# Rework of the first layer's convolution and SiLU stage: padded staging buffers removed, elementwise work moved from GpSimd to VectorE, group tails overlapped with the next group

A Trainium2 kernel in raw Bass, reviewed for correctness before it was run.

## The reference

~~~python
import math
import jax, jax.numpy as jnp
from jax import lax
import numpy as np
D_MODEL = 1024
BATCH = 1
SEQ = 512
DEPTH = 2
CHUNK = 64
N_MIXERS = 2
N_SSD_LAYERS = (DEPTH + 1) // 2
N_SWA_LAYERS = DEPTH // 2
EPS = 1e-6
D_FF = 4 * D_MODEL
SSD_HEAD_DIM = 64
SSD_INNER = (3 * D_MODEL) // 2
SSD_HEADS = SSD_INNER // SSD_HEAD_DIM
SSD_GROUPS = 4
SSD_STATE = 128
SSD_CONV = 4
SSD_GN = SSD_GROUPS * SSD_STATE
SSD_CONV_DIM = SSD_INNER + 2 * SSD_GN
SSD_IN = SSD_INNER + SSD_CONV_DIM + SSD_HEADS
SWA_HEAD_DIM = 64
SWA_Q_HEADS = D_MODEL // SWA_HEAD_DIM
SWA_KV_HEADS = 4
SWA_WINDOW = 128
SWA_WINDOW_CHUNKS = SWA_WINDOW // CHUNK
SWA_Q_WIDTH = SWA_Q_HEADS * SWA_HEAD_DIM
SWA_KV_WIDTH = SWA_KV_HEADS * SWA_HEAD_DIM
SWA_IN = SWA_Q_WIDTH + 2 * SWA_KV_WIDTH
MEM_TOKENS = 256
MEM_HEADS = 4
MEM_HEAD_DIM = 128
MEM_WIDTH = MEM_HEADS * MEM_HEAD_DIM
REL_BUCKETS = 32
REL_MAX_DIST = 128
kernel_name = "hybrid_ssd_swa_sink_memxattn_trunk"
def rmsnorm(x, g):
    xf = x.astype(jnp.float32)
    y = xf * lax.rsqrt(jnp.mean(xf * xf, axis=-1, keepdims=True) + EPS)
    return (y * g.astype(jnp.float32)).astype(x.dtype)
def causal_depthwise_conv(x, w, b):
    k = w.shape[0]
    c = x.shape[-1]
    y = lax.conv_general_dilated(x, w[:, None, :].astype(x.dtype), window_strides=(1,),
                                 padding=[(k - 1, 0)],
                                 dimension_numbers=("NWC", "WIO", "NWC"),
                                 feature_group_count=c)
    return y + b.astype(x.dtype)
def ssd_chunked_scan(xh, dt, A, Bm, Cm):
    b, s = xh.shape[:2]
    nc = s // CHUNK
    r = SSD_HEADS // SSD_GROUPS
    f32 = jnp.float32
    X = (xh.astype(f32) * dt[..., None]).reshape(b, nc, CHUNK, SSD_GROUPS, r, SSD_HEAD_DIM)
    dA = (dt * A).reshape(b, nc, CHUNK, SSD_GROUPS, r)
    Bc = Bm.astype(f32).reshape(b, nc, CHUNK, SSD_GROUPS, SSD_STATE)
    Cc = Cm.astype(f32).reshape(b, nc, CHUNK, SSD_GROUPS, SSD_STATE)
    cs = jnp.cumsum(dA, axis=2)
    causal = jnp.tril(jnp.ones((CHUNK, CHUNK), dtype=bool))[None, None, :, :, None, None]
    seg = cs[:, :, :, None] - cs[:, :, None, :]
    Lmat = jnp.exp(jnp.where(causal, seg, -jnp.inf))
    CB = jnp.einsum("bclgn,bcsgn->bclsg", Cc, Bc)
    y_diag = jnp.einsum("bclsgr,bcsgrp->bclgrp", CB[..., None] * Lmat, X)
    decay_states = jnp.exp(cs[:, :, -1:] - cs)
    states = jnp.einsum("bclgn,bclgrp->bcgrpn", Bc, X * decay_states[..., None])
    chunk_decay = jnp.exp(cs[:, :, -1])
    def step(h, inp):
        dec, st = inp
        return dec[..., None, None] * h + st, h
    h0 = jnp.zeros((b, SSD_GROUPS, r, SSD_HEAD_DIM, SSD_STATE), f32)
    _, prev = lax.scan(step, h0, (jnp.moveaxis(chunk_decay, 1, 0), jnp.moveaxis(states, 1, 0)))
    prev = jnp.moveaxis(prev, 0, 1)
    y_off = jnp.einsum("bclgn,bcgrpn->bclgrp", Cc, prev) * jnp.exp(cs)[..., None]
    return (y_diag + y_off).reshape(b, s, SSD_HEADS, SSD_HEAD_DIM)
def ssd_mixer(zxbcdt, conv_w, conv_b, dt_bias, A_log, D_skip, gate_norm):
    b, s = zxbcdt.shape[:2]
    z = zxbcdt[..., :SSD_INNER]
    xBC = zxbcdt[..., SSD_INNER:SSD_INNER + SSD_CONV_DIM]
    dt_raw = zxbcdt[..., SSD_INNER + SSD_CONV_DIM:]
    xBC = jax.nn.silu(causal_depthwise_conv(xBC, conv_w, conv_b))
    xh = xBC[..., :SSD_INNER].reshape(b, s, SSD_HEADS, SSD_HEAD_DIM)
    Bm = xBC[..., SSD_INNER:SSD_INNER + SSD_GN].reshape(b, s, SSD_GROUPS, SSD_STATE)
    Cm = xBC[..., SSD_INNER + SSD_GN:].reshape(b, s, SSD_GROUPS, SSD_STATE)
    dt = jax.nn.softplus((dt_raw + dt_bias).astype(jnp.float32))
    A = -jnp.exp(A_log.astype(jnp.float32))
    y = ssd_chunked_scan(xh, dt, A, Bm, Cm)
    y = y + D_skip.astype(jnp.float32)[:, None] * xh.astype(jnp.float32)
    y = y.reshape(b, s, SSD_INNER) * jax.nn.silu(z.astype(jnp.float32))
    yg = y.reshape(b, s, SSD_GROUPS, SSD_INNER // SSD_GROUPS)
    yg = yg * lax.rsqrt(jnp.mean(yg * yg, axis=-1, keepdims=True) + EPS)
    y = yg.reshape(b, s, SSD_INNER) * gate_norm.astype(jnp.float32)
    return y.astype(zxbcdt.dtype)
def t5_bucket(rel):
    nb = REL_BUCKETS // 2
    max_exact = nb // 2
    base = jnp.where(rel > 0, nb, 0)
    n = jnp.abs(rel)
    large = max_exact + (jnp.log(jnp.maximum(n, 1).astype(jnp.float32) / max_exact)
                         / math.log(REL_MAX_DIST / max_exact) * (nb - max_exact)).astype(jnp.int32)
    large = jnp.minimum(large, nb - 1)
    return base + jnp.where(n < max_exact, n, large)
def swa_sink_attention(q, k, v, sinks, rel_bias):
    b, s = q.shape[:2]
    nc = s // CHUNK
    g = SWA_Q_HEADS // SWA_KV_HEADS
    band = SWA_WINDOW_CHUNKS * CHUNK
    pad = band - CHUNK
    qb = q.reshape(b, nc, CHUNK, SWA_KV_HEADS, g, SWA_HEAD_DIM)
    kp = jnp.pad(k, ((0, 0), (pad, 0), (0, 0), (0, 0)))
    vp = jnp.pad(v, ((0, 0), (pad, 0), (0, 0), (0, 0)))
    kb = jnp.concatenate([kp[:, w * CHUNK:w * CHUNK + s].reshape(b, nc, CHUNK, SWA_KV_HEADS, SWA_HEAD_DIM)
                          for w in range(SWA_WINDOW_CHUNKS)], axis=2)
    vb = jnp.concatenate([vp[:, w * CHUNK:w * CHUNK + s].reshape(b, nc, CHUNK, SWA_KV_HEADS, SWA_HEAD_DIM)
                          for w in range(SWA_WINDOW_CHUNKS)], axis=2)
    scores = jnp.einsum("bcqkgd,bcjkd->bkgcqj", qb, kb,
                        preferred_element_type=jnp.float32) * (SWA_HEAD_DIM ** -0.5)
    qi = jnp.arange(CHUNK)[:, None]
    kj = jnp.arange(band)[None, :]
    bucket = t5_bucket((kj - pad) - qi)
    bias = jnp.transpose(rel_bias.astype(jnp.float32)[bucket], (2, 0, 1))
    scores = scores + bias.reshape(SWA_KV_HEADS, g, CHUNK, band)[None, :, :, None]
    key_pos = jnp.arange(nc)[:, None] * CHUNK - pad + jnp.arange(band)[None, :]
    valid = (key_pos >= 0)[None, None, None, :, None, :]
    scores = jnp.where(valid, scores, -jnp.inf)
    sink = sinks.astype(jnp.float32).reshape(1, SWA_KV_HEADS, g, 1, 1, 1)
    m = jnp.maximum(jnp.max(scores, axis=-1, keepdims=True), sink)
    p = jnp.exp(scores - m)
    denom = jnp.sum(p, axis=-1, keepdims=True) + jnp.exp(sink - m)
    p = (p / denom).astype(v.dtype)
    out = jnp.einsum("bkgcqj,bcjkd->bcqkgd", p, vb)
    return out.reshape(b, s, SWA_Q_WIDTH)
def memory_cross_attention(q_flat, mem_kv):
    b, s = q_flat.shape[:2]
    q = q_flat.reshape(b, s, MEM_HEADS, MEM_HEAD_DIM)
    mk = mem_kv[..., :MEM_WIDTH].reshape(b, -1, MEM_HEADS, MEM_HEAD_DIM)
    mv = mem_kv[..., MEM_WIDTH:].reshape(b, -1, MEM_HEADS, MEM_HEAD_DIM)
    sc = jnp.einsum("bshd,bmhd->bhsm", q, mk, preferred_element_type=jnp.float32) * (MEM_HEAD_DIM ** -0.5)
    p = jax.nn.softmax(sc, axis=-1).astype(mv.dtype)
    return jnp.einsum("bhsm,bmhd->bshd", p, mv).reshape(b, s, MEM_WIDTH)
def squared_relu_mlp(u, w_up, w_down):
    return jnp.square(jax.nn.relu(u @ w_up)) @ w_down
def setup_inputs(seed: int = 0) -> dict:
    key = jax.random.key(seed)
    ks = jax.random.split(key, 32)
    f32 = jnp.float32
    def nrm(k, shape, scale):
        return jax.random.normal(k, shape, f32) * scale
    def gain(k, shape):
        return 1.0 + 0.02 * jax.random.normal(k, shape, f32)
    dt0 = jnp.exp(jax.random.uniform(ks[5], (N_SSD_LAYERS, SSD_HEADS), f32,
                                     math.log(1e-3), math.log(1e-1)))
    return {
        "x": nrm(ks[0], (BATCH, SEQ, D_MODEL), 1.0),
        "mem": nrm(ks[1], (BATCH, MEM_TOKENS, D_MODEL), 1.0),
        "ssd_w_in": nrm(ks[2], (N_SSD_LAYERS, D_MODEL, SSD_IN + MEM_WIDTH), D_MODEL ** -0.5),
        "ssd_conv_w": nrm(ks[3], (N_SSD_LAYERS, SSD_CONV, SSD_CONV_DIM), SSD_CONV ** -0.5),
        "ssd_conv_b": nrm(ks[4], (N_SSD_LAYERS, SSD_CONV_DIM), 0.02),
        "ssd_dt_bias": dt0 + jnp.log(-jnp.expm1(-dt0)),
        "ssd_A_log": jnp.log(jax.random.uniform(ks[6], (N_SSD_LAYERS, SSD_HEADS), f32, 1.0, 16.0)),
        "ssd_D": gain(ks[7], (N_SSD_LAYERS, SSD_HEADS)),
        "ssd_gate_norm": gain(ks[8], (N_SSD_LAYERS, SSD_INNER)),
        "ssd_w_out": nrm(ks[9], (N_SSD_LAYERS, SSD_INNER + MEM_WIDTH, D_MODEL), (SSD_INNER + MEM_WIDTH) ** -0.5),
        "swa_w_in": nrm(ks[10], (N_SWA_LAYERS, D_MODEL, SWA_IN + MEM_WIDTH), D_MODEL ** -0.5),
        "swa_sinks": nrm(ks[11], (N_SWA_LAYERS, SWA_Q_HEADS), 0.5),
        "swa_w_out": nrm(ks[12], (N_SWA_LAYERS, SWA_Q_WIDTH + MEM_WIDTH, D_MODEL), (SWA_Q_WIDTH + MEM_WIDTH) ** -0.5),
        "rel_bias": nrm(ks[13], (REL_BUCKETS, SWA_Q_HEADS), 0.5),
        "mem_norm": gain(ks[14], (DEPTH, D_MODEL)),
        "w_mem_kv": nrm(ks[15], (DEPTH, D_MODEL, 2 * MEM_WIDTH), D_MODEL ** -0.5),
        "norm_mix_pre": gain(ks[16], (DEPTH, D_MODEL)),
        "norm_mix_post": gain(ks[17], (DEPTH, D_MODEL)),
        "norm_mlp_pre": gain(ks[18], (DEPTH, D_MODEL)),
        "norm_mlp_post": gain(ks[19], (DEPTH, D_MODEL)),
        "w_up": nrm(ks[20], (DEPTH, D_MODEL, D_FF), D_MODEL ** -0.5),
        "w_down": nrm(ks[21], (DEPTH, D_FF, D_MODEL), D_FF ** -0.5),
    }
def reference(x, mem, ssd_w_in, ssd_conv_w, ssd_conv_b, ssd_dt_bias, ssd_A_log, ssd_D,
              ssd_gate_norm, ssd_w_out, swa_w_in, swa_sinks, swa_w_out, rel_bias,
              mem_norm, w_mem_kv, norm_mix_pre, norm_mix_post, norm_mlp_pre, norm_mlp_post,
              w_up, w_down):
    b, s = x.shape[:2]
    h = x
    for i in range(DEPTH):
        j = i // N_MIXERS
        mem_kv = rmsnorm(mem, mem_norm[i]) @ w_mem_kv[i]
        u = rmsnorm(h, norm_mix_pre[i])
        if i % N_MIXERS == 0:
            proj = u @ ssd_w_in[j]
            y_mix = ssd_mixer(proj[..., :SSD_IN], ssd_conv_w[j], ssd_conv_b[j], ssd_dt_bias[j],
                              ssd_A_log[j], ssd_D[j], ssd_gate_norm[j])
            y_mem = memory_cross_attention(proj[..., SSD_IN:], mem_kv)
            w_out = ssd_w_out[j]
        else:
            proj = u @ swa_w_in[j]
            q = proj[..., :SWA_Q_WIDTH].reshape(b, s, SWA_Q_HEADS, SWA_HEAD_DIM)
            k = proj[..., SWA_Q_WIDTH:SWA_Q_WIDTH + SWA_KV_WIDTH].reshape(b, s, SWA_KV_HEADS, SWA_HEAD_DIM)
            v = proj[..., SWA_Q_WIDTH + SWA_KV_WIDTH:SWA_IN].reshape(b, s, SWA_KV_HEADS, SWA_HEAD_DIM)
            y_mix = swa_sink_attention(q, k, v, swa_sinks[j], rel_bias)
            y_mem = memory_cross_attention(proj[..., SWA_IN:], mem_kv)
            w_out = swa_w_out[j]
        mixed = jnp.concatenate([y_mix, y_mem], axis=-1) @ w_out
        h = h + rmsnorm(mixed, norm_mix_post[i])
        f = squared_relu_mlp(rmsnorm(h, norm_mlp_pre[i]), w_up[i], w_down[i])
        h = h + rmsnorm(f, norm_mlp_post[i])
    return h
_drawn_inputs = setup_inputs
def setup_inputs(seed=0):
    import zlib
    import numpy as np
    out = dict(_drawn_inputs(seed))
    spreads = {}
    factors = {'ssd_D': 30.753,
     'ssd_gate_norm': 3.814,
     'swa_sinks': 26.293,
     'mem_norm': 8.0,
     'norm_mix_post': 3.111,
     'norm_mlp_pre': 3.383,
     'norm_mlp_post': 3.557,
     'rel_bias': 8.0}
    for name, (base, spread) in spreads.items():
        noise = np.random.default_rng([zlib.crc32(name.encode()), seed]).standard_normal(out[name].shape)
        drawn = base * np.exp(spread * noise) if base else spread * noise
        out[name] = __import__('jax').numpy.asarray(drawn.astype(out[name].dtype))
    for name, factor in factors.items():
        out[name] = (out[name] * factor).astype(out[name].dtype)
    return out
~~~

## The kernel before

This version passed the check below.

Parts that the change does not touch are left out, as marked.

~~~python
import math
from contextlib import ExitStack
import numpy as np
import concourse.bass as bass
from concourse import mybir
F32 = mybir.dt.float32
F32R = mybir.dt.float32r
ALU = mybir.AluOpType
ACT = mybir.ActivationFunctionType
AX = mybir.AxisListType
P = 128
T, D, FF, M = 512, 1024, 4096, 256
KT, NT, MT = D // P, T // P, M // P
EPS = 1e-6
HD, SH, SG, SR = 64, 24, 4, 6
SI = SH * HD
XBC = SI + 2 * SG * P
TAPS = 4
C_DT, C_QM0 = SI + XBC, SI + XBC + SH
QH, KVH, CH = 16, 4, 64
NCH = T // CH
MH = 4
NBUCKET, REL = 32, 192
LOOK = 3
B_MEM, N_MEM = 0, 0
B_Q0, N_Q0 = 4, 4
B_Z, N_Z, G_Z = 5, 5, 3
B_X, N_X, G_X = 8, 8, 5
B_W0, N_W0 = 13, 13
B_F0, N_F0 = 17, 15
B_KV, N_KV = 33, 27
B_QA, N_QA = 34, 28
B_Q1, N_Q1 = 35, 29
B_QB, N_QB = 36, 30
B_W1, N_W1 = 37, 31
B_F1, N_F1 = 40, 33
N_PANELS = 4 * (B_F1 + 16)
ARENA = 211968
POOL = 83456
# ... lines 40 to 49 left out
def build(nc, a, out):
    ctx = ExitStack()
    with ctx:
        def sem(name):
            return ctx.enter_context(nc.semaphore(name))
        base = (nc.sbuf_base + 31) // 32 * 32
        ctx.enter_context(nc.sbuf_tensor("arena", [P, ARENA // 4], F32))
# ... lines 57 to 93 left out
        mhi = [put("mhi0", [P, KT, M], F32R, 32), put("mhi1", [P, KT, M], F32R, 64)]
        mlo = [put("mlo0", [P, KT, M], F32R, 40), put("mlo1", [P, KT, M], F32R, 72)]
        sq0 = [put(f"sq0{i}", [P, T], F32, 48 + 2 * i) for i in range(2)]
        ub0 = [put(f"ub0{i}", [P, T], F32, 52 + 2 * i) for i in range(2)]
        rstd_m = put("rstd_m", [P, M], F32, 56)
        par_rows = put("par_rows", [P, 2, P], F32, 60)
        rb = put("rb", [NBUCKET, QH], F32, 61)
        onehot = put("onehot", [NBUCKET, REL], F32, 61.25)
        rel_t = put("rel_t", [QH, REL], F32, 62.25)
        sz = put("sz", [P, NT, 3, 512], F32, 0)
        sz_t = sz[:, :, :, :].rearrange("p t a n -> p t (a n)")
        xbcT = put("xbcT", [P, G_X, 4, T], F32, 24)
        xbc_t = xbcT[:, :, :, :].rearrange("p j b t -> p (j b) t")
        qmT0 = put("qmT0", [P, MH, T], F32, 24)
        mp0 = [put(f"mp0{i}", [P, 2, M], F32, 32 + 2 * i) for i in range(2)]
        mpT0 = [put(f"mpT0{i}", [P, MT, T], F32, 36 + 4 * i) for i in range(2)]
        ymhi0 = put("ymhi0", [P, MH, T], F32R, 64)
        ymlo0 = put("ymlo0", [P, MH, T], F32R, 72)
        xpad = [put(f"xpad{i}", [P, TAPS - 1 + T], F32, 84 + 2.03125 * i) for i in range(2)]
        conv = [put(f"conv{i}", [P, T], F32, 88.0625 + 2 * i) for i in range(2)]
        tanh = [put(f"tanh{i}", [P, T], F32, 80 + 2 * i) for i in range(2)]
        dtw = put("dtw", [P, KT, SH], F32, 85)
        dthi = put("dthi", [P, KT, SH], F32R, 86)
        dtlo = put("dtlo", [P, KT, SH], F32R, 87)
        dtT = put("dtT", [SH, T], F32, 88)
        Xdt = put("Xdt", [P, SH, HD], F32, 80)
        yacc = put("yacc", [P, SH, HD], F32, 94)
        Xdec = [put(f"Xdec{i}", [P, SR, HD], F32, 100 + 1.5 * i) for i in range(2)]
        yoff = put("yoff", [P, SR, HD], F32, 103)
        ysq = put("ysq", [P, SR * HD], F32, 104.5)
        state = put("state", [P, SH, HD], F32, 106)
        Btok = put("Btok", [P, SG, P], F32, 112)
        CBm = put("CBm", [P, SG, P], F32, 114)
        Eseg = [put(f"Eseg{i}", [P, 3, P], F32, 116 + 1.5 * i) for i in range(2)]
        Mseg = [put(f"Mseg{i}", [P, 3, P], F32, 119 + 1.5 * i) for i in range(2)]
        seg_in = [put(f"seg_in{i}", [P, 3, P], F32, 122 + 1.5 * i) for i in range(2)]
        y0hi = put("y0hi", [P, 12, T], F32R, 24)
        y0lo = put("y0lo", [P, 12, T], F32R, 94)
# ... lines 132 to 140 left out
        V = put("V", [P, NT, KVH * CH], F32, 8)
# ... lines 142 to 162 left out
        G = [ctx.enter_context(nc.psum_tensor(f"G{i}", [P, 512], F32)) for i in range(4)]
        X = [ctx.enter_context(nc.psum_tensor(f"X{i}", [P, 512], F32)) for i in range(4)]
# ... lines 165 to 170 left out
        mem_in, x_in, par_in, dtw_in, bc_in = (
            sem(n) for n in ("mem_in", "x_in", "par_in", "dtw_in", "bc_in"))
        rel_in, sink_in, bias_in = sem("rel_in"), sem("sink_in"), sem("bias_in")
        consts = sem("consts")
        dve_step, pool_step = sem("dve_step"), sem("pool_step")
        eps_done = sem("eps_done")
        par_tr, par_done = sem("par_tr"), sem("par_done")
        rel_mm, rel_sb, rel_out = sem("rel_mm"), sem("rel_sb"), sem("rel_out")
        tr_ready = sem("tr_ready")
        h_ready = sem("h_ready")
        sq_ready, sq_used = sem("sq_ready"), sem("sq_used")
        hsq_ready, hsq_added = sem("hsq_ready"), sem("hsq_added")
        cmean_ready, croot_ready, diag_ready, rrow_ready = (
            sem(n) for n in ("cmean_ready", "croot_ready", "diag_ready", "rrow_ready"))
        rstd_ready = sem("rstd_ready")
        root_ready = sem("root_ready")
        u_ready, uhi_ready, ulo_ready = sem("u_ready"), sem("uhi_ready"), sem("ulo_ready")
        psq_ready, psq_added = sem("psq_ready"), sem("psq_added")
        xbc_step = sem("xbc_step")
        z_tanh, conv_step, conv_ready, x_tanh, xbc_done = (
            sem(n) for n in ("z_tanh", "conv_step", "conv_ready", "x_tanh", "xbc_done"))
        dthi_done, dtlo_done, dt_mm, dt_copied, dt_tr = (
            sem(n) for n in ("dthi_done", "dtlo_done", "dt_mm", "dt_copied", "dt_tr"))
        dt_act, dt_dve = sem("dt_act"), sem("dt_dve")
        cs_mm, cs_exp = sem("cs_mm"), sem("cs_exp")
        s_tr, s_xread, s_bread, s_cb, s_cbm = (
            sem(n) for n in ("s_tr", "s_xread", "s_bread", "s_cb", "s_cbm"))
        s_in, s_seg, s_exp, s_m = sem("s_in"), sem("s_seg"), sem("s_exp"), sem("s_m")
        s_xdec, s_st, s_state, s_decayed = (
            sem(n) for n in ("s_xdec", "s_st", "s_state", "s_decayed"))
        s_off, s_y, s_yread, s_gated, s_gsq = (
            sem(n) for n in ("s_off", "s_y", "s_yread", "s_gated", "s_gsq"))
        gate_root, gate_done = sem("gate_root"), sem("gate_done")
        y_tr, y_hi, y_lo = sem("y_tr"), sem("y_hi"), sem("y_lo")
        ma_s, ma_neg, ma_exp, ma_p, ma_tr, ma_pT, ma_o, ma_hi, ma_lo = (
            sem(n) for n in ("ma_s", "ma_neg", "ma_exp", "ma_p", "ma_tr", "ma_pT", "ma_o", "ma_hi", "ma_lo"))
        hidsq_done, hhi_done, hid_done = sem("hidsq_done"), sem("hhi_done"), sem("hid_done")
# ... lines 208 to 212 left out
        skew = nc.dram_tensor("bias_rows", (QH, CH * REL), F32, kind="Internal").ap()
# ... lines 214 to 276 left out
                for half in range(2):
                    sp.wait_ge(o_copied[half], x + 1)
                sp.dma_start(o[:, :, cols], o_tok[:, :, cols]).then_inc(o_sent, 16)
            sp.wait_ge(o_sent, 16 * (KT // 2))
        @block.gpsimd
        def _(ps):
            ps.memset(ident[:, :], 0.0).then_inc(pool_step, 1)
            ps.memset(upper[:, :], 1.0).then_inc(pool_step, 1)
            ps.memset(after[:, :], 1.0).then_inc(pool_step, 1)
            ps.wait_ge(pool_step, 3)
            ps.affine_select(out=ident[:, :], in_=ident[:, :], compare_op=ALU.not_equal, fill=1.0,
                             base=0, pattern=[[-1, P]], channel_multiplier=1).then_inc(consts, 1)
            ps.memset(mean[:, :], 1.0 / D).then_inc(consts, 1)
            ps.affine_select(out=upper[:, :], in_=upper[:, :], compare_op=ALU.is_ge, fill=0.0,
                             base=0, pattern=[[1, P]], channel_multiplier=-1).then_inc(consts, 1)
            ps.affine_select(out=after[:, :], in_=after[:, :], compare_op=ALU.is_gt, fill=0.0,
                             base=0, pattern=[[-1, P]], channel_multiplier=1).then_inc(consts, 1)
            ps.memset(ones[:, :], 1.0).then_inc(consts, 1)
            ps.wait_ge(rel_out, 16)
            with ps.Fori(0, G_X) as j:
                for b in range(4):
                    ps.wait_ge(x_tanh, 4 * j + b + 1)
                    ps.tensor_tensor(xbcT[:, j, b, :], tanh[b % 2][:, :], conv[b % 2][:, :],
                                     ALU.mult).then_inc(xbc_step, 1)
                    ps.wait_ge(xbc_step, 4 * j + b + 1)
                    ps.tensor_tensor(xbcT[:, j, b, :], xbcT[:, j, b, :], conv[b % 2][:, :],
                                     ALU.add).then_inc(xbc_done, 1)
            ps.wait_ge(consts, 5)
            ps.wait_ge(dt_dve, 12)
            ps.wait_ge(cs_exp, 1)
            dA, aft, tot = (small[:, r, :].rearrange("p (t h) -> p t h", t=NT) for r in (R_DA, R_AFT, R_TOT))
            def decay(u):
                c, g = divmod(u, SG)
                gh = slice(SR * g, SR * g + SR)
                ps.wait_ge(s_state, u - SG + 1)
                ps.wait_ge(s_off, u - SG + 1)
                ps.tensor_tensor(state[:, gh, :], state[:, gh, :],
                                 tot[:, c, gh].unsqueeze(2).to_broadcast([P, SR, HD]),
                                 ALU.mult).then_inc(s_decayed, 1)
            for c in range(NT):
                for g in range(SG):
                    u = SG * c + g
                    for r in range(2):
                        h0 = SR * g + 3 * r
                        if u >= 1:
# ... lines 322 to 336 left out
            def add_squares(m):
                for k in range(1, KT):
                    ps.wait_ge(hsq_ready, 8 * (m - 2) + k + 1)
                    if k >= 2:
                        ps.wait_ge(hsq_added, 7 * (m - 2) + k - 1)
                    ps.tensor_tensor(sqsum[:, :], sqsum[:, :], sq[k % 2][:, :], ALU.add).then_inc(hsq_added, 1)
            add_squares(2)
            add_squares(3)
            for b in (2, 3):
                ps.wait_ge(bank_free[b], N_KV + 1)
            ps.tensor_copy(V2[0:CH, :, :], V[0:CH, :, :]).then_inc(v2_done, 1)
            ps.tensor_copy(V2[CH:P, 1:NT, :], V[CH:P, 0:NT - 1, :]).then_inc(v2_done, 1)
            add_squares(4)
        @block.scalar
        def _(act):
# ... lines 352 to 367 left out
            def hi(blk, q):
# ... lines 369 to 371 left out
                if not (isinstance(blk, int) and blk == 0):
                    act.wait_ge(panel_done, 4 * blk + q - 3)
                act.activation(whi[q][:, :, :], raw[q % 2][:, :, :], ACT.Copy).then_inc(hi_done, 1)
            def ahead(blk, qs=range(4)):
                for q in qs:
# ... lines 377 to 387 left out
            def u_hi(c0, dst, bufs):
                for k in range(KT):
                    act.wait_ge(u_ready, c0 + k + 1)
                    act.activation(dst[:, k, :], bufs[k % 2][:, 0:dst.shape[2]], ACT.Copy).then_inc(uhi_ready, 1)
            def root_column(n):
                act.wait_ge(cmean_ready, n + 1)
                act.activation(rcol[:, 0, :], X[0][:, 0:NT], ACT.Sqrt, bias=eps[:, 0:1]).then_inc(croot_ready, 1)
            def root_row(m):
                root_column(2 * m - 3)
                act.wait_ge(rrow_ready, 2 * m - 2)
                act.activation(rstd[:, :], X[1][:, :], ACT.Copy).then_inc(rstd_ready, 1)
            def pre_norm(m, gain):
                for k in range(KT):
                    act.wait_ge(h_ready, 8 * m + k + 1)
                    act.activation(uhi[:, k, :], hT[:, k, :], ACT.Copy, scale=gain[:, k:k + 1]).then_inc(uhi_ready, 1)
                    if k == 0:
                        act.wait_ge(cmean_ready, 2 * m - 3)
# ... lines 405 to 410 left out
            def mem_copy(i, j):
                n = 2 * i + j
                for b in range(4):
                    group_ready(act, N_MEM + n, 4 * (B_MEM + n) + 4, b)
                    dst = memKT[i][:, b, :] if j == 0 else memV[i][:, b // 2, M * (b % 2):M * (b % 2) + M]
                    act.activation(dst, G[b][:, 0:M], ACT.Copy).then_inc(bank_free[b], 1)
            act.wait_ge(eps_done, 1)
            for q in range(2):
                hi(0, q)
            act.wait_ge(rel_mm, 1)
            act.activation(rel_t[:, :], X[3][0:QH, 256:256 + REL], ACT.Copy).then_inc(rel_sb, 1)
            act.wait_ge(rel_sb, 1)
            act.dma_start(skew.rearrange("h (q r) -> h q r", r=REL),
                          rel_t[:, :].unsqueeze(1).to_broadcast([QH, CH, REL])).then_inc(rel_out, 16)
            squares(0, memT, sq0)
            hi(0, 2)
# ... lines 427 to 440 left out
            act.wait_ge(dtw_in, 16)
            act.activation(dthi[:, :, :], dtw[:, :, :], ACT.Copy).then_inc(dthi_done, 1)
            def memory_exp(i, mp, B, n):
                act.wait_ge(ma_neg, 8 * i + n + 1)
# ... lines 445 to 450 left out
            def memory_step(i, mp, mpT, yh, B, n):
                h, tp = divmod(n, 2)
                act.wait_ge(ma_tr, 8 * i + n + 1)
                act.activation(mpT[h % 2][:, :, 256 * tp:256 * tp + 256],
                               B[2][:, :].rearrange("p (m n) -> p m n", m=MT), ACT.Copy).then_inc(ma_pT, 1)
                if n + 1 < 2 * MH:
                    memory_exp(i, mp, B, n + 1)
                if tp == 0 and h >= 1:
                    memory_out(i, yh, B, h - 1)
            def memory_out(i, yh, B, h):
                act.wait_ge(ma_o, 4 * i + h + 1)
                act.activation(yh[:, h, :], B[3][:, :], ACT.Copy).then_inc(ma_hi, 1)
            ahead(B_Q0)
            for b in range(4):
                group_ready(act, N_Q0, 4 * B_Q0 + 4, b)
                act.activation(qmT0[:, b, :], G[b][:, :], ACT.Copy, scale=float(P) ** -0.5).then_inc(bank_free[b], 1)
            for j in range(G_Z):
                for q in range(4):
                    ahead(B_Z + j, (q,))
                    n = 4 * j + q - 2
                    if n == -2:
                        act.wait_ge(dt_mm, 1)
                        act.activation(dtT[:, :], X[1][0:SH, :], ACT.Copy).then_inc(dt_copied, 1)
                        act.wait_ge(bc_in, 48)
                        act.activation(small[:, R_A, 0:SH], bcast[:, 1, :], ACT.Exp).then_inc(dt_act, 1)
                        act.wait_ge(dt_dve, 2)
                        act.activation(small[:, R_E, :], small[:, R_ABS, :], ACT.Exp, scale=-1.0).then_inc(dt_act, 1)
                        act.wait_ge(dt_dve, 3)
                        act.activation(small[:, R_LN, :], small[:, R_1E, :], ACT.Ln).then_inc(dt_act, 1)
                    elif n == -1:
                        memory_exp(0, mp0, X, 0)
                    elif n < 2 * MH:
                        memory_step(0, mp0, mpT0, ymhi0, X, n)
                    elif n == 2 * MH:
                        memory_out(0, ymhi0, X, MH - 1)
                for b in range(4):
                    group_ready(act, N_Z + j, 4 * (B_Z + j) + 4, b)
                    if b >= 2 or j >= 1:
                        act.wait_ge(bank_free[(b + 2) % 4], N_Z + j + b // 2)
                    act.activation(tanh[b % 2][:, :], G[b][:, :], ACT.Tanh, scale=0.5).then_inc(z_tanh, 1)
            with act.Fori(0, G_X) as j:
                ahead(B_X + j)
                def x_copy(b):
                    group_ready(act, N_X + j, 4 * (B_X + j) + 4, b)
                    act.activation(xpad[b % 2][:, TAPS - 1:], G[b][:, :], ACT.Copy)
                    act.wait_ge(xbc_done, 4 * j + b + 1)
                    act.activation(conv[b % 2][:, :], G[b][:, :], ACT.Identity, scale=conv_w[:, TAPS - 1, j, b:b + 1],
                                   bias=conv_b[:, j, b:b + 1]).then_inc(bank_free[b], 1)
                def x_tanh_of(b):
                    act.wait_ge(conv_ready, 4 * j + b + 1)
                    act.activation(tanh[b % 2][:, :], conv[b % 2][:, :], ACT.Tanh).then_inc(x_tanh, 1)
                x_copy(0)
                x_copy(1)
                for b in range(2, 4):
                    x_tanh_of(b - 2)
                    x_copy(b)
                x_tanh_of(2)
                x_tanh_of(3)
            act.wait_ge(cs_mm, 3)
            act.activation(small[:, R_CS:R_TOT + 1, :],
                           X[1][:, 0:3 * NT * SH].rearrange("p (a n) -> p a n", a=3), ACT.Exp).then_inc(cs_exp, 1)
            def gate_square(u):
                c, g = divmod(u, SG)
                act.wait_ge(s_gated, u + 1)
                act.activation(ysq[:, :], sz_t[:, c, 384 * g:384 * g + 384], ACT.Square,
                               accum_out=gsum[:, 0, u:u + 1]).then_inc(s_gsq, 1)
            for c in range(NT):
                act.wait_ge(s_tr, 4 * c + 4)
                if c > 0:
                    act.wait_ge(s_st, SG * c)
                act.activation(Btok[:, :, :], G[3][:, :].rearrange("p (a n) -> p a n", a=SG),
                               ACT.Copy).then_inc(s_bread, 1)
                for g in range(SG):
                    u = SG * c + g
                    for r in range(2):
                        act.wait_ge(s_seg, 2 * u + r + 1)
# ... lines 527 to 538 left out
            act.activation(gsum[:, 1, :], gsum[:, 0, :], ACT.Sqrt, bias=eps[:, 0:1],
                           scale=SG / SI).then_inc(gate_root, 1)
            act.wait_ge(rel_out, 16)
            rowsv = skew[:, CH - 1:CH - 1 + CH * (REL - 1)].rearrange("(r s) (q n) -> s q r n", s=2, n=REL - 1)
            for s in range(2):
                act.dma_start(bias[CH * s:CH * s + CH, :, :], rowsv[s][:, :, 0:P]).then_inc(bias_in, 16)
            for f in range(12):
                act.wait_ge(y_tr, f + 1)
                act.activation(y0hi[:, f, :], X[f % 2][:, :], ACT.Copy, scale=g_gate[:, f:f + 1]).then_inc(y_hi, 1)
            def post_square(m, k, buf, src):
                if k >= 2:
                    act.wait_ge(psq_added, 8 * m + k - 1)
                act.activation(buf, src, ACT.Square).then_inc(psq_ready, 1)
            def out_proj(n0, blk, pan, m):
                act.activation(eps[:, 4:5], eps[:, 0:1], ACT.Sqrt)
                for j in range(2):
# ... lines 555 to 557 left out
                    for b in range(4):
                        group_ready(act, n0 + j, 4 * blk + pan * (j + 1), b)
                        act.activation(outT[:, j, b, :], G[b][:, :], ACT.Copy).then_inc(bank_free[b], 1)
                        act.wait_ge(bank_free[b], n0 + j + 1)
                        post_square(m, 4 * j + b, sq[b % 2][:, :], outT[:, j, b, :])
            def mlp(i, n0, blk):
                def up(f, j, first=False):
                    if first:
                        ahead(blk, (1, 2))
# ... lines 567 to 570 left out
                    def square(b):
                        act.wait_ge(bank_free[b], n0 + 6 * f + j + 1)
                        act.activation(sq[b % 2][:, :], ub[b % 2][:, :], ACT.Square).then_inc(hidsq_done, 1)
                    def hid_hi(b):
                        act.wait_ge(hidsq_done, c + b + 1)
                        act.activation(hidhi[:, j, b, :], sq[b % 2][:, :], ACT.Copy).then_inc(hhi_done, 1)
                    square(0)
                    for b in range(1, 4):
# ... lines 579 to 584 left out
                for f in range(2):
                    with act.Fori(1 - f, 4) as j:
                        up(f, j)
                    for j in range(2):
# ... lines 589 to 591 left out
                        for b in range(4):
                            if f == 0:
                                group_ready(act, n, 4 * b0 + 8, b)
                                act.activation(outT[:, j, b, :], G[b][:, :], ACT.Copy).then_inc(bank_free[b], 1)
                            else:
                                act.wait_ge(bank_free[b], n + 1)
                                post_square(2 * i + 1, 4 * j + b, sq[b % 2][:, :], outT[:, j, b, :])
            out_proj(N_W0, B_W0, 8, 0)
# ... lines 600 to 609 left out
            for b in (2, 3):
                group_ready(act, N_KV, 4 * B_KV + 4, b)
                for t in (2 * b - 4, 2 * b - 3):
                    va = act.activation(V[:, t, :], G[b][:, 256 * (t % 2):256 * (t % 2) + 256],
                                        ACT.Copy, scale=rcol[:, 1, t:t + 1])
                va.then_inc(bank_free[b], 1)
            def w_exp(u):
                w = P if u % NCH else CH
# ... lines 618 to 623 left out
            def w_out(u):
                hf, c = divmod(u, NCH)
                act.wait_ge(a_o, u + 1)
                act.activation(y1hi[:, 4 * hf:4 * hf + 4, CH * c:CH * c + CH],
                               X[3][:, 0:256].rearrange("p (r q) -> p r q", r=4), ACT.Copy).then_inc(a_hi, 1)
            def w_step(u):
                w = P if u % NCH else CH
                act.wait_ge(a_tr, u + 1)
                act.activation(pT[u % 2][0:w, :, :, :],
                               X[2][0:w, :].rearrange("p (r s q) -> p r s q", r=4, s=2), ACT.Copy).then_inc(a_pT, 1)
                if u + 1 < 2 * NCH:
                    w_exp(u + 1)
# ... lines 636 to 662 left out
        def _(dve):
# ... lines 664 to 691 left out
            def post_add(m, k):
# ... lines 693 to 695 left out
                else:
                    dve.wait_ge(psq_added, 8 * m + k)
                    dve.tensor_tensor(sqsum[:, :], sqsum[:, :], sq[k % 2][:, :], ALU.add).then_inc(psq_added, 1)
            def root_diagonal(n):
                dve.wait_ge(croot_ready, n + 1)
# ... lines 701 to 704 left out
            def post_norm(m, gain, gain_pre=None, blk=None):
# ... lines 706 to 714 left out
                for k in range(KT):
# ... lines 716 to 720 left out
                    dve.wait_ge(dve_step, steps[0])
                    dve.tensor_tensor(hT[:, k, :], hT[:, k, :], ub[k % 2][:, :], ALU.add).then_inc(h_ready, 1)
                if gain_pre is not None:
                    u_lo(KT - 1)
# ... lines 725 to 793 left out
            def memory_lo(i, yh, yl, B, h):
                dve.wait_ge(ma_hi, 4 * i + h + 1)
                dve.tensor_tensor(yl[:, h, :], B[3][:, :], yh[:, h, :].bitcast(F32), ALU.subtract).then_inc(ma_lo, 1)
            def memory_step(i, mp, yh, yl, B, n):
                h, tp = divmod(n, 2)
# ... lines 799 to 806 left out
                    memory_lo(i, yh, yl, B, h - 1)
            ahead(B_Q0)
            for j in range(G_Z):
                for q in range(4):
                    ahead(B_Z + j, (q,))
                    n = 4 * j + q - 2
                    if n == -2:
                        softplus()
                    elif n == -1:
                        maxima(0, X, 0)
                    elif n < 2 * MH:
                        memory_step(0, mp0, ymhi0, ymlo0, X, n)
                    elif n == 2 * MH:
                        memory_lo(0, ymhi0, ymlo0, X, MH - 1)
                for b in range(4):
                    dve.wait_ge(z_tanh, 4 * j + b + 1)
                    dve.scalar_tensor_tensor(out=sz[:, b, j, :], in0=tanh[b % 2][:, :], scalar=1.0,
                                             in1=G[b][:, :], op0=ALU.add, op1=ALU.mult).then_inc(bank_free[b], 1)
            for i in range(2):
                dve.memset(xpad[i][:, 0:TAPS - 1], 0.0).then_inc(xbc_done, 1)
            dve.wait_ge(xbc_done, 2)
            with dve.Fori(0, G_X) as j:
                ahead(B_X + j)
                for b in range(4):
                    dve.wait_ge(bank_free[b], N_X + j + 1)
                    c, x = conv[b % 2][:, :], xpad[b % 2]
                    for n, w in enumerate((2, 1, 0)):
                        if n > 0:
                            dve.wait_ge(conv_step, 8 * j + 2 * b + n)
                        dve.scalar_tensor_tensor(out=c, in0=x[:, w:w + T], scalar=conv_w[:, w, j, b:b + 1], in1=c,
                                                 op0=ALU.mult, op1=ALU.add).then_inc(conv_ready if w == 0 else conv_step, 1)
            cs, dt = by_tile(R_CS), by_tile(R_DT)
            def masked(u):
                g = u % SG
                for r in range(2):
                    dve.wait_ge(s_exp, 2 * u + r + 1)
                    if u >= 1:
                        dve.wait_ge(s_y, u)
                    dve.tensor_tensor(Mseg[r][:, :, :], Eseg[r][:, :, :],
                                      CBm[:, g:g + 1, :].to_broadcast([P, 3, P]), ALU.mult).then_inc(s_m, 1)
            def finish(u):
                c, g = divmod(u, SG)
                gh = slice(SR * g, SR * g + SR)
                if c > 0:
                    dve.wait_ge(s_off, u - SG + 1)
                    dve.tensor_tensor(yoff[:, :, :], Obank[g % 2][:, 0:384].rearrange("p (h d) -> p h d", d=HD),
                                      cs[:, c, gh].unsqueeze(2).to_broadcast([P, SR, HD]), ALU.mult)
                dve.wait_ge(s_y, u + 1)
                dve.tensor_tensor(yacc[:, gh, :], Ybank[g % 2][:, 0:384].rearrange("p (h d) -> p h d", d=HD),
                                  yacc[:, gh, :], ALU.add).then_inc(s_yread, 1)
                dve.wait_ge(s_yread, u + 1)
                if c > 0:
# ... lines 859 to 862 left out
                if c < NT - 1:
# ... lines 864 to 867 left out
                    else:
                        dve.wait_ge(s_decayed, u - SG + 1)
                        dve.tensor_tensor(state[:, gh, :], new, state[:, gh, :], ALU.add).then_inc(s_state, 1)
            dve.wait_ge(cs_exp, 1)
            for c in range(NT):
# ... lines 873 to 912 left out
            def mlp(i, n0, blk):
                def up(f, j, first=False):
                    if first:
                        ahead(blk, (1, 2))
# ... lines 917 to 921 left out
                    def relu(b):
                        group_ready(dve, n0 + 6 * f + j, 4 * (blk + 8 * f + j) + 4, b)
                        dve.scalar_tensor_tensor(out=ub[b % 2][:, :], in0=G[b][:, :], scalar=0.0,
                                                 in1=rstd[:, :], op0=ALU.max, op1=ALU.mult).then_inc(bank_free[b], 1)
                    def hid_lo(b):
                        dve.wait_ge(hhi_done, c + b + 1)
# ... lines 928 to 937 left out
                for f in range(2):
                    with dve.Fori(1 - f, 4) as j:
                        up(f, j)
                    for j in range(2):
# ... lines 942 to 944 left out
                        if f == 1:
                            for b in range(4):
                                group_ready(dve, n, 4 * b0 + 8, b)
                                dve.wait_ge(bank_free[b], n0 + 5 + j)
                                dve.tensor_tensor(outT[:, j, b, :], G[b][:, :], outT[:, j, b, :],
                                                  ALU.add).then_inc(bank_free[b], 1)
                                if b >= 1:
                                    post_add(2 * i + 1, 4 * j + b - 1)
# ... lines 953 to 961 left out
            for b in range(2):
                group_ready(dve, N_KV, 4 * B_KV + 4, b)
                for s in range(2):
                    half = slice(CH * s, CH * s + CH)
                    tt = dve.tensor_tensor(kT[:, 2 * b + s, :], G[b][half, :], rstd[half, :], ALU.mult)
                tt.then_inc(bank_free[b], 1)
            def queries(n, blk, j):
                for b in range(4):
                    group_ready(dve, n, 4 * blk + 4, b)
                    for s in range(2):
                        half = slice(CH * s, CH * s + CH)
                        tt = dve.tensor_tensor(qT[:, 4 * j + b, :, s, :],
                                               G[b][half, :].rearrange("p (c q) -> p c q", q=CH),
                                               rstd[half, :].rearrange("p (c q) -> p c q", q=CH), ALU.mult)
                    tt.then_inc(bank_free[b], 1)
            ahead(B_QA)
            queries(N_QA, B_QA, 0)
# ... lines 979 to 1051 left out
        def _(pe):
# ... lines 1053 to 1122 left out
            def root_row(n):
                pe.wait_ge(diag_ready, n + 1)
                pe.matmul(X[1][:, :], ones[:, :], ub[1][:, :], start=True, stop=True).then_inc(rrow_ready, 1)
            def post_mean(m):
                pe.wait_ge(psq_added, 8 * m + 8)
# ... lines 1128 to 1145 left out
            pe.wait_ge(par_done, 2)
            pe.matmul(X[3][0:QH, 256:256 + REL], rb[:, :], onehot[:, :], start=True, stop=True).then_inc(rel_mm, 1)
            pe.wait_ge(mem_in, 16)
            for j in range(4):
# ... lines 1150 to 1177 left out
            def memory_values(i, mpT, B, h):
                pe.wait_ge(ma_pT, 8 * i + 2 * h + 2)
                if 4 * i + h >= 1:
                    pe.wait_ge(ma_lo, 4 * i + h)
                for mt in range(MT):
                    mm = pe.matmul(B[3][:, :], memV[i][:, mt, P * h:P * h + P], mpT[h % 2][:, mt, :],
# ... lines 1184 to 1207 left out
            def z_behind(j):
                def after_bank(q, b):
# ... lines 1210 to 1216 left out
                    elif n == -1 and b == 0:
                        for x in range(4):
                            pe.wait_ge(bank_free[x], N_Q0 + 1)
                        pe.wait_ge(dt_dve, 1)
                        memory_scores(0, qmT0, X, 0)
# ... lines 1222 to 1228 left out
            with pe.Fori(0, G_X) as j:
                gemm(N_X + j, B_X + j, 4, weights_still(u_of), u_wait(U0[1]))
            pe.wait_ge(consts, 5)
            pe.wait_ge(dt_dve, 12)
            for x, st in enumerate((upper, after, ones)):
                pe.matmul(X[1][:, NT * SH * x:NT * SH * (x + 1)], st[:, :], small[:, R_DA, :],
                          start=True, stop=True).then_inc(cs_mm, 1)
            def segments(u):
                for r in range(2):
# ... lines 1238 to 1240 left out
                    pe.matmul(X[r][:, 0:384], after[:, :], seg_in[r][:, :, :].rearrange("p a n -> p (a n)"),
                              start=True, stop=True).then_inc(s_seg, 1)
            def unit(u):
                c, g = divmod(u, SG)
                chunk = slice(P * c, P * c + P)
                gh = slice(SR * g, SR * g + SR)
                if c < NT - 1:
                    pe.wait_ge(s_xdec, u + 1)
                    if u >= 1:
                        pe.wait_ge(s_state, u)
                    pe.matmul(Sbank[:, 0:384], Btok[:, g, :], Xdec[u % 2][:, :, :].rearrange("p h d -> p (h d)"),
                              start=True, stop=True).then_inc(s_st, 1)
                if u >= 2:
                    pe.wait_ge(s_yread, u - 1)
                if c > 0:
                    pe.wait_ge(s_state, u - SG + 1)
                    pe.matmul(Obank[g % 2][:, 0:384], xbc_t[:, 16 + g, chunk],
                              state[:, gh, :].rearrange("p h d -> p (h d)"), start=True, stop=True).then_inc(s_off, 1)
                for r in range(2):
                    pe.wait_ge(s_m, 2 * u + r + 1)
                    for x in range(3):
                        h = 3 * r + x
                        mm = pe.matmul(Ybank[g % 2][:, HD * h:HD * h + HD], Mseg[r][:, x, :], Xdt[:, SR * g + h, :],
                                       start=True, stop=True)
                mm.then_inc(s_y, 1)
            pe.wait_ge(xbc_done, 22)
            pe.wait_ge(cs_exp, 1)
            for c in range(NT):
                chunk = slice(P * c, P * c + P)
                for j in range(4):
                    if c == 0:
                        pe.wait_ge(bank_free[j], N_X + G_X)
                    elif j == 0:
                        pe.wait_ge(s_state, SG * c)
                        pe.wait_ge(s_yread, SG * c)
                        pe.wait_ge(s_cbm, c)
                    for x in range(4):
                        ct = 4 * j + x
                        tr = pe.transpose(G[j][:, P * x:P * x + P], xbc_t[:, ct, chunk], ident[:, :])
                    tr.then_inc(s_tr, 1)
                segments(SG * c)
                pe.wait_ge(s_bread, c + 1)
                for g in range(SG):
                    mm = pe.matmul(G[3][:, P * g:P * g + P], xbc_t[:, 12 + g, chunk], xbc_t[:, 16 + g, chunk],
# ... lines 1285 to 1306 left out
            def y0_wait(kt):
                if kt < 12:
                    pe.wait_ge(y_lo, kt + 1)
                else:
                    pe.wait_ge(ma_lo, kt - 11)
            for j in range(2):
                if j == 0:
# ... lines 1314 to 1371 left out
            def behind(u0):
                def after_bank(q, b):
                    u = u0 + q
                    if u < 0:
                        if b == 3:
                            for x in range(4):
                                pe.wait_ge(bank_free[x], N_QA + 1)
                            w_scores(0)
                    elif b == 0:
# ... lines 1381 to 1390 left out
            for u in range(7, 2 * NCH):
                if u == 7:
                    for b in range(4):
                        pe.wait_ge(bank_free[b], N_QB + 1)
                if u + 1 < 2 * NCH:
                    w_scores(u + 1)
# ... lines 1397 to 1403 left out
            memory_values(1, mpT1, G, MH - 1)
            pe.wait_ge(ma_lo, 2 * MH)
            def y1_of(kt):
                if kt < 8:
                    return y1hi[:, kt, :], y1lo[:, kt, :]
                return ymhi1[:, kt - 8, :], ymlo1[:, kt - 8, :]
            def y1_wait(kt):
                if kt < 8:
                    pe.wait_ge(a_lo, 2 * NCH)
                else:
                    pe.wait_ge(ma_lo, 4 + kt - 7)
            for j in range(2):
                gemm(N_W1 + j, B_W1 + j, 6, weights_still(y1_of), y1_wait, q0=2 * j)
# ... lines 1417 to 1426 left out
_INS = ["x", "mem", "ssd_w_in", "ssd_conv_w", "ssd_conv_b", "ssd_dt_bias", "ssd_A_log", "ssd_D",
        "ssd_gate_norm", "ssd_w_out", "swa_w_in", "swa_sinks", "swa_w_out", "rel_bias", "mem_norm",
        "w_mem_kv", "norm_mix_pre", "norm_mix_post", "norm_mlp_pre", "norm_mlp_post", "w_up", "w_down"]
def kernel(**inputs):
# ... lines 1431 to 1436 left out
    aps = {name: nc.dram_tensor(f"in_{name}", v.shape, mybir.dt.from_np(v.dtype), kind="ExternalInput").ap()
           for name, v in given.items()}
    out = nc.dram_tensor("out", (1, T, D), F32, kind="ExternalOutput").ap()
# ... lines 1440 to 1443 left out
~~~

## The change

The convolution's raw input is now copied from PSUM straight into its slot of `xbcT`. VectorE applies the three earlier taps as shifted adds into four `conv` buffers, so the padded `xpad` buffers and their zero prefix go away. SiLU becomes one VectorE `scalar_tensor_tensor`, `(tanh + 1) * conv`, in place of two GpSimd instructions. Taps and tanh of group `j - 1` are interleaved in pairs with the weight splitting of group `j`, so ScalarE and VectorE stay busy while the GEMM runs.

~~~diff
--- before.py
+++ after.py
@@ -108,10 +108,9 @@
         mp0 = [put(f"mp0{i}", [P, 2, M], F32, 32 + 2 * i) for i in range(2)]
         mpT0 = [put(f"mpT0{i}", [P, MT, T], F32, 36 + 4 * i) for i in range(2)]
         ymhi0 = put("ymhi0", [P, MH, T], F32R, 64)
         ymlo0 = put("ymlo0", [P, MH, T], F32R, 72)
-        xpad = [put(f"xpad{i}", [P, TAPS - 1 + T], F32, 84 + 2.03125 * i) for i in range(2)]
-        conv = [put(f"conv{i}", [P, T], F32, 88.0625 + 2 * i) for i in range(2)]
+        conv = [put(f"conv{i}", [P, T], F32, 84 + 2 * i) for i in range(4)]
         tanh = [put(f"tanh{i}", [P, T], F32, 80 + 2 * i) for i in range(2)]
         dtw = put("dtw", [P, KT, SH], F32, 85)
         dthi = put("dthi", [P, KT, SH], F32R, 86)
         dtlo = put("dtlo", [P, KT, SH], F32R, 87)
@@ -185,9 +184,8 @@
         rstd_ready = sem("rstd_ready")
         root_ready = sem("root_ready")
         u_ready, uhi_ready, ulo_ready = sem("u_ready"), sem("uhi_ready"), sem("ulo_ready")
         psq_ready, psq_added = sem("psq_ready"), sem("psq_added")
-        xbc_step = sem("xbc_step")
         z_tanh, conv_step, conv_ready, x_tanh, xbc_done = (
             sem(n) for n in ("z_tanh", "conv_step", "conv_ready", "x_tanh", "xbc_done"))
         dthi_done, dtlo_done, dt_mm, dt_copied, dt_tr = (
             sem(n) for n in ("dthi_done", "dtlo_done", "dt_mm", "dt_copied", "dt_tr"))
@@ -291,17 +289,8 @@
                              base=0, pattern=[[1, P]], channel_multiplier=-1).then_inc(consts, 1)
             ps.affine_select(out=after[:, :], in_=after[:, :], compare_op=ALU.is_gt, fill=0.0,
                              base=0, pattern=[[-1, P]], channel_multiplier=1).then_inc(consts, 1)
             ps.memset(ones[:, :], 1.0).then_inc(consts, 1)
-            ps.wait_ge(rel_out, 16)
-            with ps.Fori(0, G_X) as j:
-                for b in range(4):
-                    ps.wait_ge(x_tanh, 4 * j + b + 1)
-                    ps.tensor_tensor(xbcT[:, j, b, :], tanh[b % 2][:, :], conv[b % 2][:, :],
-                                     ALU.mult).then_inc(xbc_step, 1)
-                    ps.wait_ge(xbc_step, 4 * j + b + 1)
-                    ps.tensor_tensor(xbcT[:, j, b, :], xbcT[:, j, b, :], conv[b % 2][:, :],
-                                     ALU.add).then_inc(xbc_done, 1)
             ps.wait_ge(consts, 5)
             ps.wait_ge(dt_dve, 12)
             ps.wait_ge(cs_exp, 1)
             dA, aft, tot = (small[:, r, :].rearrange("p (t h) -> p t h", t=NT) for r in (R_DA, R_AFT, R_TOT))
@@ -487,26 +476,30 @@
                     group_ready(act, N_Z + j, 4 * (B_Z + j) + 4, b)
                     if b >= 2 or j >= 1:
                         act.wait_ge(bank_free[(b + 2) % 4], N_Z + j + b // 2)
                     act.activation(tanh[b % 2][:, :], G[b][:, :], ACT.Tanh, scale=0.5).then_inc(z_tanh, 1)
-            with act.Fori(0, G_X) as j:
-                ahead(B_X + j)
-                def x_copy(b):
+            def x_tanh_pair(g, b0):
+                for b in (b0, b0 + 1):
+                    act.wait_ge(conv_ready, 4 * g + b + 1)
+                    act.activation(tanh[b % 2][:, :], conv[b][:, :], ACT.Tanh).then_inc(x_tanh, 1)
+            def x_group(j, before):
+                for q in range(4):
+                    ahead(B_X + j, (q,))
+                    if before and q % 2:
+                        x_tanh_pair(j - 1, q - 1)
+                for b in range(4):
                     group_ready(act, N_X + j, 4 * (B_X + j) + 4, b)
-                    act.activation(xpad[b % 2][:, TAPS - 1:], G[b][:, :], ACT.Copy)
-                    act.wait_ge(xbc_done, 4 * j + b + 1)
-                    act.activation(conv[b % 2][:, :], G[b][:, :], ACT.Identity, scale=conv_w[:, TAPS - 1, j, b:b + 1],
+                    act.activation(xbcT[:, j, b, :], G[b][:, :], ACT.Copy)
+                    if before:
+                        act.wait_ge(xbc_done, 4 * j + b - 3)
+                    act.activation(conv[b][:, :], G[b][:, :], ACT.Identity, scale=conv_w[:, TAPS - 1, j, b:b + 1],
                                    bias=conv_b[:, j, b:b + 1]).then_inc(bank_free[b], 1)
-                def x_tanh_of(b):
-                    act.wait_ge(conv_ready, 4 * j + b + 1)
-                    act.activation(tanh[b % 2][:, :], conv[b % 2][:, :], ACT.Tanh).then_inc(x_tanh, 1)
-                x_copy(0)
-                x_copy(1)
-                for b in range(2, 4):
-                    x_tanh_of(b - 2)
-                    x_copy(b)
-                x_tanh_of(2)
-                x_tanh_of(3)
+            act.wait_ge(ma_lo, MH)
+            x_group(0, False)
+            with act.Fori(1, G_X) as j:
+                x_group(j, True)
+            x_tanh_pair(G_X - 1, 0)
+            x_tanh_pair(G_X - 1, 2)
             act.wait_ge(cs_mm, 3)
             act.activation(small[:, R_CS:R_TOT + 1, :],
                            X[1][:, 0:3 * NT * SH].rearrange("p (a n) -> p a n", a=3), ACT.Exp).then_inc(cs_exp, 1)
             def gate_square(u):
@@ -821,21 +814,35 @@
                 for b in range(4):
                     dve.wait_ge(z_tanh, 4 * j + b + 1)
                     dve.scalar_tensor_tensor(out=sz[:, b, j, :], in0=tanh[b % 2][:, :], scalar=1.0,
                                              in1=G[b][:, :], op0=ALU.add, op1=ALU.mult).then_inc(bank_free[b], 1)
-            for i in range(2):
-                dve.memset(xpad[i][:, 0:TAPS - 1], 0.0).then_inc(xbc_done, 1)
-            dve.wait_ge(xbc_done, 2)
-            with dve.Fori(0, G_X) as j:
-                ahead(B_X + j)
-                for b in range(4):
-                    dve.wait_ge(bank_free[b], N_X + j + 1)
-                    c, x = conv[b % 2][:, :], xpad[b % 2]
-                    for n, w in enumerate((2, 1, 0)):
+            def convolve_pair(g, b0):
+                for b in (b0, b0 + 1):
+                    dve.wait_ge(bank_free[b], N_X + g + 1)
+                for n, w in enumerate((2, 1, 0)):
+                    for b in (b0, b0 + 1):
                         if n > 0:
-                            dve.wait_ge(conv_step, 8 * j + 2 * b + n)
-                        dve.scalar_tensor_tensor(out=c, in0=x[:, w:w + T], scalar=conv_w[:, w, j, b:b + 1], in1=c,
-                                                 op0=ALU.mult, op1=ALU.add).then_inc(conv_ready if w == 0 else conv_step, 1)
+                            dve.wait_ge(conv_step, 8 * g + 2 * b0 + 2 * n + b - b0 - 1)
+                        c = conv[b][:, TAPS - 1 - w:]
+                        dve.scalar_tensor_tensor(out=c, in0=xbcT[:, g, b, 0:T - (TAPS - 1 - w)],
+                                                 scalar=conv_w[:, w, g, b:b + 1], in1=c, op0=ALU.mult,
+                                                 op1=ALU.add).then_inc(conv_ready if w == 0 else conv_step, 1)
+            def silu_pair(g, b0):
+                for b in (b0, b0 + 1):
+                    dve.wait_ge(x_tanh, 4 * g + b + 1)
+                    dve.scalar_tensor_tensor(out=xbcT[:, g, b, :], in0=tanh[b % 2][:, :], scalar=1.0,
+                                             in1=conv[b][:, :], op0=ALU.add, op1=ALU.mult).then_inc(xbc_done, 1)
+            ahead(B_X)
+            with dve.Fori(1, G_X) as j:
+                for q in range(4):
+                    ahead(B_X + j, (q,))
+                    if q % 2 == 0:
+                        convolve_pair(j - 1, q)
+                    else:
+                        silu_pair(j - 1, q - 1)
+            for b in (0, 2):
+                convolve_pair(G_X - 1, b)
+                silu_pair(G_X - 1, b)
             cs, dt = by_tile(R_CS), by_tile(R_DT)
             def masked(u):
                 g = u % SG
                 for r in range(2):
@@ -1262,9 +1269,9 @@
                         h = 3 * r + x
                         mm = pe.matmul(Ybank[g % 2][:, HD * h:HD * h + HD], Mseg[r][:, x, :], Xdt[:, SR * g + h, :],
                                        start=True, stop=True)
                 mm.then_inc(s_y, 1)
-            pe.wait_ge(xbc_done, 22)
+            pe.wait_ge(xbc_done, 20)
             pe.wait_ge(cs_exp, 1)
             for c in range(NT):
                 chunk = slice(P * c, P * c + P)
                 for j in range(4):
~~~

## The check

The check is the build for the chip, then a run in the instruction-level simulator with its race detector on. The run must end, and the outputs must be finite and agree with the reference within bounds. The ways it can end:

A. it passes
B. a data race: two accesses to the same memory (SBUF, PSUM or DRAM) that nothing orders, a PSUM bank conflict among them
C. a semaphore race: a wait that different increments can meet, or an increment or clear that is not ordered with a wait and can change what the wait sees
D. deadlock or hang: instructions wait on each other for ever, whether the build finds the cycle, the simulator stops, or the run times out
E. NaN or inf turns up in an output or on the way
F. wrong values: finite, but they differ from the reference by more than the check allows
G. a read of memory that was never written or still holds another tile's data, or an access out of bounds
H. the build refuses the kernel: no space, an operand or instruction that the hardware rules do not allow, or a check of the builder such as low-precision accumulation
I. the chip stops the program with an error

## The review, before the run

**Least trusted: who may first write `xbcT`.** It sits at 24 KiB of the pool region and is 5·4·2 = 40 KiB long, so it covers 24–64. Its older tenants include:
- `qmT0` at 24–32, `mp0` at 32–36, `mpT0` at 36–44.
- `mhi0`, `mlo0`, `sq0`, `ub0`, `rstd_m` at 32–57.
- `par_rows` at 60, `rb` at 61, `onehot` at 61.25, `rel_t` at 62.25–63.

Before the change only GpSimd wrote `xbcT`, after `ps.wait_ge(rel_out, 16)`. That wait is deleted. The first writer is now ScalarE, with `act.activation(xbcT[:, j, b, :], G[b][:, :], ACT.Copy)`.

The new guard `act.wait_ge(ma_lo, MH)` covers the memory-attention tenants. The fourth `ma_lo` follows the last `ma_o`, so PE has finished with `qmT0` and `mpT0`. `rb` and `onehot` are covered because ScalarE waited on `rel_mm`. `par_rows` was consumed earlier in PE order.

`rel_t` is different. Its last reader is the DMA `act.dma_start(skew..., rel_t...)`, which completes only through `rel_out`. Issuing it from ScalarE does not order its read before ScalarE's later writes. The Trainium skill's DMA page says that only the full completion increment shows that a transfer is done.

`xbcT[:, 4, 3, :]` starts at 24 + 2·19 = 62 KiB and ends at 64, over all of `rel_t`. The only remaining visible wait on `rel_out` is ScalarE's own, after the gate, long after group 4. No other engine is shown waiting on it, so no transitive path exists. In practice the DMA has probably finished by then, so the values would be right, but nothing orders the two accesses.

**Other aliases.** `conv` at 84–92 covers `dtw`, `dthi`, `dtlo` and `dtT`. ScalarE has waited on `dt_mm` and `dt_dve` ≥ 3, so their readers are done. `Xdt` at 80–86 later reuses `tanh` and `conv[0]`. VectorE writes it after its `x_tanh` waits and after its `s_tr` wait, which PE signals only behind its own wait on `xbc_done`.

**Buffer reuse.**
- `conv[b]`: the rewrite waits `xbc_done ≥ 4j+b-3`, which is exactly the SiLU of `(j-1, b)`.
- `tanh`: the second pair waits on `conv_ready` from instructions that follow the first pair's SiLU in VectorE order.
- Raw `xbcT`: the copy precedes the `bank_free[b]` increment on the same engine. The old `xpad` copy relied on the same order.

**Counts.**
- `conv_step` gets 4 per pair and 8 per group. With base 8g+2·b0, the waits are base+1 and +2 for the second tap, then +3 and +4 for the third. Each meets the preceding write of its own buffer.
- `conv_ready`, `x_tanh` and `xbc_done` each reach 20. PE's wait correctly changes from 22 to 20, since the two memset increments are gone.

**Deadlock.**
- ScalarE's tanh pair at q=1 needs VectorE's taps from q=0.
- VectorE's SiLU at q=1 needs only that tanh.
- The q=3 pair repeats this after both engines' q=2 work.
- Every bank of group `j-1` is freed before ScalarE waits on panels of group `j`. No cycle was found.
- The loops match: ScalarE runs groups 0, then 1–4, then a tail. VectorE runs `ahead(B_X)`, then 1–4, then a tail.

**Values.** Tap w is shifted by 3-w with a matching source length, so it stays causal and the implicit zeros are correct. The coefficients are already halved, and `(tanh + 1) * conv` equals the old `tanh * conv + conv`. Full-width writes initialise both buffers.

**GpSimd.** It now reaches `cs_exp` directly. That still puts it behind all ScalarE tanh work and the GEMMs, and it touches no `xbcT` or `conv` afterwards.

**Build.** Shapes, fp32 alignment and partition starts are legal. The `j - 1` indices stay within 0–3.

Chances: A 0.12, B 0.77, C 0.02, D 0.03, E 0.01, F 0.02, G 0.01, H 0.02, I 0.00.

Forecast: B

## The result

The version failed with a data race.

~~~text
RaceCondition: Single-core race (core 0)
WRITE(xbcT_97) without proper synchronization with prior op READ(rel_t_95) that updates rel_out to 16, but this WRITE only waited on rel_out >= 0. The prior op is SDMA packets on HWDGE queue of Activation (qActDynamicHW) engines 0,1,2,3,4,5,6,7,8,9,10,11,12,13,14,15 (#15 on engine 0).
Prior Instruction I-1145 : ACT DMACopy wait:S[rel_sb]>=1 out=[dt.float32@bias_rows_set:[[192, 1024], [1, 1], [1, 192]]] in=[dt.float32@rel_t_95_set:[[192, 16], [0, 64], [1, 192]]] queue=qActDynamicHW mode=Copy oob_is_err=True cce_op=AluOpType.bypass single_packet=False ant_dge_precooked=False  update:S[rel_out]+=16
Current Instruction I-1654 : ACT Activation out=[dt.float32@xbcT_97_set:R[Activation_tmp_1652][[10240, 128], [1, 512]]] in=[dt.float32@G3_set:[[512, 128], [1, 512]], 0, 1, 0] func=ActivationFunctionType.Copy 
~~~

## The repair

A later version passed the same check. Against the failing version:

~~~diff
--- before.py
+++ after.py
@@ -488,18 +488,19 @@
                         x_tanh_pair(j - 1, q - 1)
                 for b in range(4):
                     group_ready(act, N_X + j, 4 * (B_X + j) + 4, b)
                     act.activation(xbcT[:, j, b, :], G[b][:, :], ACT.Copy)
                     if before:
                         act.wait_ge(xbc_done, 4 * j + b - 3)
                     act.activation(conv[b][:, :], G[b][:, :], ACT.Identity, scale=conv_w[:, TAPS - 1, j, b:b + 1],
                                    bias=conv_b[:, j, b:b + 1]).then_inc(bank_free[b], 1)
             act.wait_ge(ma_lo, MH)
+            act.wait_ge(rel_out, 16)
             x_group(0, False)
             with act.Fori(1, G_X) as j:
                 x_group(j, True)
             x_tanh_pair(G_X - 1, 0)
             x_tanh_pair(G_X - 1, 2)
             act.wait_ge(cs_mm, 3)
             act.activation(small[:, R_CS:R_TOT + 1, :],
                            X[1][:, 0:3 * NT * SH].rearrange("p (a n) -> p a n", a=3), ACT.Exp).then_inc(cs_exp, 1)
             def gate_square(u):
~~~

## Why

**The fault.** Taking the `xbcT` writes away from GpSimd and making a ScalarE copy the first of them lost an ordering edge. Before the change, the writers of `xbcT` shown were GpSimd's two `tensor_tensor` instructions, and GpSimd first ran `ps.wait_ge(rel_out, 16)`. The change deletes that block with its wait. The new first writer is ScalarE's `act.activation(xbcT[:, j, b, :], G[b][:, :], ACT.Copy)`, and no wait on `rel_out` came with it.

**Why `rel_out` matters to `xbcT`.** The two tensors share memory. `xbcT` is put at 24 and holds 5·4 slots of 512 floats, 2 KiB each. Slot 4j+b therefore starts at 24 + 2·(4j+b) KiB. `rel_t` is put at 62.25 and holds 192 floats, so it covers 62.25 to 63 KiB. Only slot 19, `xbcT[:, 4, 3, :]` at 62 to 64 KiB, overlaps it.

The reported write agrees with that arithmetic. Its input is `G3`, so b = 3. Its row pitch is 10240 elements, which is 40 KiB, and its start is held in a register, as in the `Fori` body. By the layout, the trip that collides is j = 4, the last.

**The order of events.** ScalarE fills `rel_t`, waits on `rel_sb`, and issues `act.dma_start(skew..., rel_t...)`, which adds 16 to `rel_out` when it completes. ScalarE goes on without waiting. The DMA engines read `rel_t` on their own time.

Issuing a DMA and later writing its source from the same engine does not order the two. The message says so: the write "only waited on rel_out >= 0", and the prior operation is SDMA packets on ScalarE's queue. The guard that was added, `act.wait_ge(ma_lo, MH)`, covers the memory-attention buffers and has no link to this DMA. ScalarE's other wait, `act.wait_ge(rel_out, 16)` before the `bias` loads, comes after all of the `xbcT` writes and cannot help.

**The repair.** It is one line, `act.wait_ge(rel_out, 16)`, placed on ScalarE just before `x_group(0, False)`. After it, every `xbcT` copy is issued only once the full increment has arrived, so the read of `rel_t` is over.

This cures the race and does not merely quiet the checker: it is the completion signal of the operation that must finish first, and it sits on the engine that writes first; VectorE's later writes to a slot follow that engine's `bank_free` increment. It can create no cycle, because the DMA was issued earlier on the same queue and the wait that gates it, on `rel_sb`, has already passed. The version with this line passed the same check.

**Lines that have nothing to do with it.** The repair leaves untouched the tap order, the `conv_step` waits, the four `conv` buffers, the single-instruction SiLU, the `xbc_done` count of 20 and the interleaving with `ahead`. The passing run shows that they need no correction under this check.

**What is not settled.** A wait just before the j = 4, b = 3 copy would be later and by the layout sufficient, but it is not run. The failing run stopped at the race, so whether its values would have been right is not shown. The passing run suggests that the arithmetic was sound.

## On a chip

Nothing on a chip would enforce the order: the Trainium skill's DMA page says that only the full completion increment shows that the data has landed. If the DMA were late enough, ScalarE would overwrite `rel_t` and wrong relative-bias rows would go to DRAM without an error. In the code the DMA is issued many GEMMs before the colliding write, so harm is unlikely in practice; no chip run is shown.

## The review in hindsight

The review chose B and named the pair of accesses that the tool reported. The deciding step was to list the earlier tenants of the 24 to 64 KiB range that the code shows and to ask what orders their last readers before the new writer; it gave no separate argument for `mhi0`, `mlo0`, `sq0`, `ub0` and `rstd_m`. `rel_t` failed that test because its last reader is a DMA: "Issuing it from ScalarE does not order its read before ScalarE's later writes."

It also computed the single overlapping slot, `xbcT[:, 4, 3, :]`, which fits the message's `G3` operand. It then checked that the remaining visible wait on `rel_out` comes too late and that no other engine is shown waiting on it.

Its doubt that the values would go wrong was stated as a likelihood and kept apart from the ordering question. No flaw showed up in the parts of the review that the runs can test.

## What to carry to other kernels

When work moves from one engine to another, list the waits that stood in front of the old code and find for each what it protected, including memory that shares addresses under another name. Where the new code still touches what a deleted wait protected, that order must still come from something, such as the same wait, another that implies it or, between an engine's own compute instructions, an explicit drain. For a later compute write, even one by the engine that issued the DMA, a DMA's source must be taken as in use until something proves the read complete, as a wait for that DMA's own full completion increment does.
